# A change to a kernel

A Trainium2 kernel in raw Bass. Each change is traced through the code before it is run; then its result is given, and at the end why.

## The inputs

From the reference program:

~~~python
D_MODEL = 1024
BATCH = 1
SEQ = 512
DEPTH = 1
ATTN_WIDTH = D_MODEL // 2
ATTN_HEAD_DIM = 64
ATTN_QK_DIM = ATTN_HEAD_DIM // 2
ATTN_HEADS = ATTN_WIDTH // ATTN_HEAD_DIM
POOL_WIDTH = D_MODEL // 4
POOL_WINDOWS = (2, 4, 8, 16)
POOL_GROUPS = len(POOL_WINDOWS)
POOL_GROUP_DIM = POOL_WIDTH // POOL_GROUPS
CONV_WIDTH = D_MODEL // 4
CONV_GROUPS = 4
CONV_K = 3
MIX_WIDTH = ATTN_WIDTH + POOL_WIDTH + CONV_WIDTH
IN_WIDTH = 3 * ATTN_WIDTH + POOL_WIDTH + 3 * CONV_WIDTH
D_FF = ((8 * D_MODEL // 3 + 255) // 256) * 256
Q_BLOCK = 128
EPS = 1e-6
N_MEM = 256
BLOCK = 128
FOX_HEADS = 8
FOX_HD = 64
SWA_HEADS = 8
SWA_KV_HEADS = 2
SWA_HD = 64
WINDOW = 128
MEM_HEADS = 4
MEM_HD = 128
N_BRANCH = 3
PEER_HEADS = 8
N_KEYS = 128
N_EXPERTS = N_KEYS * N_KEYS
PEER_QD = 256
PEER_TOPK = 16
PEER_CHUNK = 128
NEG_INF = -1e30
FOX_W = FOX_HEADS * FOX_HD
SWA_W = SWA_HEADS * SWA_HD
SWA_KV_W = SWA_KV_HEADS * SWA_HD
MEM_W = MEM_HEADS * MEM_HD
_drawn_inputs = setup_inputs
def setup_inputs(seed=0):
    out = dict(first_inputs(seed))
    for name, value in second_inputs(seed + 1).items():
        if name != "x":
            out[name + "_2"] = value
    return out
def setup_inputs(seed=0):
    import zlib
    import numpy as np
    out = dict(_drawn_inputs(seed))
    spreads = {}
    factors = {'lambda_q1': 8.0,
     'lambda_k1': 8.0,
     'lambda_q2': 5.238,
     'lambda_k2': 8.0,
     'norm1_g_2': 5.862,
     'b_gate_2': 8.0,
     'fox_q_g_2': 8.0,
     'fox_k_g_2': 8.0,
     'swa_q_g_2': 8.0,
     'swa_k_g_2': 8.0,
     'swa_sinks_2': 37.2,
     'mem_norm_g_2': 8.0,
     'mem_q_g_2': 8.0,
     'mem_k_g_2': 8.0,
     'norm2_g_2': 40.035}
    for name, (base, spread) in spreads.items():
        noise = np.random.default_rng([zlib.crc32(name.encode()), seed]).standard_normal(out[name].shape)
        drawn = base * np.exp(spread * noise) if base else spread * noise
        out[name] = jnp.asarray(drawn.astype(out[name].dtype))
    for name, factor in factors.items():
        out[name] = (out[name] * factor).astype(out[name].dtype)
    return out
~~~

## The kernel

This version passes the check below. Parts that the changes do not touch are left out, as marked.

~~~python
from contextlib import ExitStack
import concourse.bass as bass
from concourse import mybir
P = 128
T = 512
QT = T // P
D = 1024
KD = D // P
DFF = 2816
FT = DFF // P
FFN_GROUPS = (8, 8, 6)
HEADS = 8
HD = 64
BUSY = 3
MEM = 256
MEM_HEADS = 4
KEYS = 128
TOPK = 16
EPS = 1e-6
NEG_INF = -1e30
LAMBDA_INIT = 0.2
SLAB = 2048
PARTS = 4
PART = SLAB // PARTS
N_ADA = 6 * D // 256
ADA_FIRST = 8
ADA_LATER_AT = 10
N_MID = 93
IN_PARTS = N_MID + N_MID % 2
PAIRS = KEYS // 2
GT = 64
TD = T - P
GB = TD // GT
U_PICKS = 8
U_BLOCKS = ((8, 0), (8, 0), (8, 0), (8, 0), (8, 0), (4, 4))
assert HEADS + U_PICKS + sum(a + b for a, b in U_BLOCKS) == PAIRS and len(U_BLOCKS) == GB and GB % 2 == 0
U_AT = HEADS + U_PICKS
HOT_AT = N_MID + U_AT
SLOTS = 128
DOTS, DOT_TOKENS = 2, 5
assert SLOTS * DOT_TOKENS == (TD - GT) * DOTS
U_GOT, V_GOT = 6, 8
STORES = 8
V_GATHERS = SLOTS // PAIRS
V_AHEAD = 3
F32 = mybir.dt.float32
F32R = mybir.dt.float32r
U32 = mybir.dt.uint32
I32 = mybir.dt.int32
ALU = mybir.AluOpType
ACT = mybir.ActivationFunctionType
AX = mybir.AxisListType.X
COLS = [("b_ada", 48), ("g_mix", 8), ("g_subln", 4), ("pool_scale", 2), ("conv", 6), ("g_ffn", 8),
        ("g_final", 8), ("g_norm1", 8), ("b_gate", 24), ("g_fox_q", 1), ("g_fox_k", 1), ("g_swa_q", 1),
        ("g_swa_k", 1), ("g_mem", 8), ("g_mem_q", 1), ("g_mem_k", 1), ("g_norm2", 8), ("b_forget", 8),
        ("sinks", 8), ("lambda", 128), ("w_forget", 64), ("w_pool", 128)]
COL_AT = {}
N_COLS = 0
for _name, _width in COLS:
    COL_AT[_name] = (N_COLS, N_COLS + _width)
    N_COLS += _width
TABLES = [("ident", 128), ("mean_all", 128), ("mean_64", 128), ("mean_128", 128), ("distance", 896),
          ("pool_recip", 1024), ("causal", 128), ("upto", 512), ("swa_distance", 256), ("swa_mask", 256), ("iota", 128),
          ("iota16", 16)]
TABLE_AT = {}
N_TABLE = 0
# ... lines 67 to 69 left out
ARENA = 18944
class Taken:
    def __init__(self, eng):
        self.eng = eng
        self.count = {}
    def take(self, sem, k=1):
        self.count[sem.name] = self.count.get(sem.name, 0) + k
        self.eng.wait_ge(sem, self.count[sem.name])
def build(nc, x_in, stream, cols_in, tables_in, mem_in, keys_in, u_rows, v_rows, out):
    g_dram = nc.dram_tensor("gates_dram", [GB, P, KEYS, GT], F32, kind="Internal").ap()
    gelu_dram = nc.dram_tensor("gelu_dram", [PAIRS, P, 2, TD], F32, kind="Internal").ap()
    with ExitStack() as ctx:
        def sb(name, shape, dt=F32):
            return ctx.enter_context(nc.sbuf_tensor(name, shape, dt))
        def sem(name):
            return ctx.enter_context(nc.semaphore(name))
        X = sb("X", [P, KD, T])
        A_hi = sb("A_hi", [P, KD, T], F32R)
        A_lo = sb("A_lo", [P, KD, T], F32R)
        with nc.sbuf_tensor("B_plain", [P, KD, T], F32) as B_plain:
            pass
        B_hi = sb("B_hi", [P, KD, T], F32R)
        with nc.sbuf_tensor("B_lo_plain", [P, KD, T], F32) as B_lo_plain:
# ... lines 93 to 95 left out
        with nc.sbuf_tensor("W_plain", [P, 4, SLAB], F32) as W_plain:
# ... lines 97 to 109 left out
        arena = sb("arena", [P, ARENA])
        two_banks = [ctx.enter_context(nc.psum_tensor(f"banks{2 * i}", [P, 1024], F32)) for i in range(4)]
        bank = [two_banks[i // 2][:, 512 * (i % 2):512 * (i % 2) + 512] for i in range(8)]
        def at(start, *shape):
            size = 1
            for n in shape:
                size *= n
            v = arena[:, start:start + size]
            if len(shape) == 2:
                v = v.rearrange("p (a b) -> p a b", b=shape[1])
            if len(shape) == 3:
                v = v.rearrange("p (a b c) -> p a b c", b=shape[1], c=shape[2])
            return v
        ident, mean_all, mean_64, mean_128 = (tab[:, i * P:(i + 1) * P] for i in range(4))
        def c_(name, i=0, n=1):
            a = COL_AT[name][0] + i
            return col[:, a:a + n]
        S = [at(512 * i, 512) for i in range(8)]
        Qt, Kt = at(4096, 4, T), at(6144, 4, T)
        V = at(8192, QT, 512)
        Ot = at(10240, 4, T)
        pool_in = at(12288, 2, 528)
        conv_in = at(13344, 2, 514)
        b_gate_t, c_gate_t = at(14372, 2, T), at(15396, 2, T)
        dist = at(16420, 896)
        pool_sum = at(17316, 2, 528)
        c_row = at(15396, 1024)
        merged = at(12288, KD, T)
        upto = at(16384, 512)
        ck = at(16896, 2, 512)
        causal = at(17920, P)
        log_f = at(18048, QT, HEADS)
        swa_nd, swa_mask, swa_bias = at(16384, 256), at(16640, 256), at(16896, 2, 256)
        mem_t = at(8192, KD, MEM)
        mem_kt, mem_v = at(6144, MEM_HEADS, MEM), at(10240, 2, 512)
        mem_o = at(8192, MEM_HEADS, T)
        recip_cnt = [at(4096 * 0 + 512 * 6, 512), at(512 * 7, 512)]
        keys = at(0, 16, KEYS)
        peer_q = at(2048, 2, 2, T)
        top_v = at(4096, QT, HEADS, 2 * TOPK)
        top_i = at(5120, QT, HEADS, 2 * TOPK)
        sum_v = at(6144, QT, HEADS, TOPK)
        sum_i = at(6656, QT, HEADS, TOPK)
        rest_a = at(7168, 2, KEYS)
        cand = at(7424, 2, 256)
        cand_rest = at(7936, 256)
        iota16 = at(8192, TOPK)
        sel = at(3072, 2, QT, P)
        iota_psum = bank[0][:, 0:KEYS]
        iota16_psum = bank[0][:, KEYS:KEYS + TOPK]
        top_f = [bank[2 + q // 2][:, 256 * (q % 2):256 * (q % 2) + 256].rearrange("p (h s) -> p h s", h=HEADS)
                 for q in range(QT)]
        eq = at(8720, 2048)
        picks = at(10768, QT, 3, P)
        iw = at(2048, 2, QT * P)
        picks_t = at(16384, 3, TD)
        index, dots, gates = at(17536, P), at(17664, P), at(17792, P)
        h_rows, y_rows = two_banks[1], two_banks[3]
        iota = at(17920, KEYS)
        hot = at(17920, 4, 2, KEYS)
        g_stage = at(0, 2, KEYS * GT)
        gate_t = [(B_plain if i < 4 else B_lo_plain)[:, 4 + i % 4, :] for i in range(KD)]
        gelu_in, g_in, prod = at(0, 2, 2 * TD), at(2048, 2, 2 * TD), at(4096, 2, 2 * TD)
        gelu_out = B_plain[:, 0:4, :]
        u_got = [(B_lo_plain[:, 2 * i:2 * i + 2, :] if i < 4 else B_plain[:, 2 * i - 4:2 * i - 2, :])
                 .rearrange("p a b -> p (a b)") for i in range(U_GOT)]
        v_got = [at(8192 + D * i, D) for i in range(V_GOT)]
        y_tok = X.rearrange("p (q a) b -> p q (a b)", q=QT)
        slab_loaded = [sem("slab_loaded0"), sem("slab_loaded1")]
        ada_loaded = [sem(f"ada_loaded{i}") for i in range(4)]
        ada_used = sem("ada_used")
        ada_times_c = sem("ada_times_c")
        zero_ready = sem("zero_ready")
# ... lines 183 to 193 left out
        act_step, dve_step = sem("act_step"), sem("dve_step")
# ... lines 195 to 225 left out
        NORMS = {
# ... lines 227 to 233 left out
        HEAD_NORMS = {
# ... lines 235 to 242 left out
        def att(kind):
# ... lines 244 to 255 left out
            if kind == "swa":
                return dict(heads=HEADS, parts=1, k0=lambda q: max(q - 1, 0), k1=lambda q: q + 1,
                            q=lambda h, p: Qt[64 * (h // 4):64 * (h // 4) + 64, h % 4, :],
                            k=lambda h, p: Kt[64 * (h // 4):64 * (h // 4) + 64, 0, :],
# ... lines 260 to 264 left out
        def units(a):
            return [(h, q) for h in range(a["heads"]) for q in range(QT)]
        BRANCHES = ("fox", "swa", "mem")
        def p_place(kind, u, p, turn0):
            return S[2 + u % 2] if kind == "diff" and p == 0 else bank[6 + (turn0 + u) % 2][:, :]
        L_SLOTS = {_kind: [S[0], S[1]] for _kind in BRANCHES}
        L_SLOTS["diff"] = [S[0], S[1], at(12288, 512), at(12800, 512)]
        recip_counts = at(512 * 6, 1024)
        def ada_rows(slab):
            return slab.rearrange("p (m i) -> p m i", m=2)
        c_rows = c_row.unsqueeze(1).to_broadcast([P, 2, D])
        def ada_place(s):
            return W_plain[:, s - 2, :] if 2 <= s < 6 else raw[:, s % 2, :]
        tile_signal = []
        @block.sync
        def _(sp):
# ... lines 281 to 285 left out
            for s in range(4):
                sp.dma_start(W_plain[:, s, :], stream[2 + s, :, :]).then_inc(ada_loaded[s], 16)
            def load_slab(n, place):
                sp.dma_start(raw[:, place, :], stream[n, :, :]).then_inc(slab_loaded[place], 16)
            for s in range(6, ADA_FIRST + 2):
                sp.wait_ge(ada_used, s - 5 if s < ADA_FIRST else s - 1)
# ... lines 292 to 309 left out
            def value_slab(s, j):
                slot = (base + j) % 2
                sp.wait_ge(slab_split, s + (j + base - N_ADA - 1))
                sp.dma_start(raw[:, slot, :], stream[s + (base + j), :, :]).then_inc(slab_loaded[slot], 16)
            def pair(s, j):
                if isinstance(s, int):
                    sp.wait_ge(g_stored[j], 8 * STORES * GB)
                    sp.wait_ge(g_stored[1 - j], 8 * STORES * GB)
                else:
                    sp.wait_ge(act_ready, s + (j - 1))
                sp.wait_ge(gelu_stored[j], s * 8 + 16)
                sp.dma_start(gelu_in[:, j, :], gelu_dram[s + j, :, :, :].rearrange("p i t -> p (i t)"))\
                    .then_inc(pair_loaded[j], 16)
                sp.dma_start(g_in[:, j, :].rearrange("p (q x) -> p q x", q=GB),
                             g_dram[:, :, bass.ds(s * 2 + 2 * j, 2), :].rearrange("q p e t -> p q (e t)"))\
                    .then_inc(pair_loaded[j], 16)
# ... lines 326 to 339 left out
            def low_of(s):
                pool.tensor_tensor(W_lo[:, s % 2, :], raw[:, s % 2, :], W_hi[:, s % 2, :].bitcast(F32), ALU.subtract)\
                    .then_inc(slab_split, 1)
            def split_whole(s):
                j = s % 2
                pool.wait_ge(slab_loaded[j], (s - j) * 8 + (8 * (N_ADA - 4) + 16))
                pool.wait_ge(slab_used, s - 1)
                pool.tensor_copy(W_hi[:, j, :], raw[:, j, :]).then_inc(slab_half, 1)
                pool.wait_ge(slab_half, s + (IN_PARTS * (PARTS - 1) + 1))
                low_of(s)
# ... lines 350 to 353 left out
                def high(part):
                    cols = slice(PART * part, PART * part + PART)
                    pool.tensor_copy(W_hi[:, j, cols], raw[:, j, cols]).then_inc(slab_half, 1)
                def low(part):
                    cols = slice(PART * part, PART * part + PART)
                    pool.wait_ge(slab_half, s * PARTS + (PARTS * j + part + 1))
                    return pool.tensor_tensor(W_lo[:, j, cols], raw[:, j, cols], W_hi[:, j, cols].bitcast(F32),
                                              ALU.subtract)
# ... lines 362 to 381 left out
            def gather(k, got, rows, gathered, used):
                n_got = len(got)
                if k >= n_got:
                    pool.wait_ge(used, k + 1 - n_got)
                pool.indirect_dma_start(got[k % n_got], None, rows,
                                        bass.IndirectOffsetOnAxis(ap=index[:, k:k + 1].bitcast(U32), axis=0))\
                    .then_inc(gathered[k % n_got], 16)
# ... lines 389 to 414 left out
            def stage():
                take(act_stage)
                take(dve_stage)
            def lin():
                n = at_["lin"]
                at_["lin"] += 1
                if n >= 4:
                    pe.wait_ge(lin_free[n % 4], n // 4)
                return n % 4
            def lin_done(last, b):
                ready_in[b] += 1
                tile_signal.append((lin_ready[b], ready_in[b]))
                last.then_inc(lin_ready[b], 1)
            def slab_done(last):
                tile_signal.append((slab_used, at_["slab"]))
                last.then_inc(slab_used, 1)
            def work():
                n = at_["work"]
                at_["work"] += 1
                if n >= 2:
                    pe.wait_ge(work_free[n % 2], n // 2)
                return n % 2
            def turn():
                n = at_["turn"]
                at_["turn"] += 1
                if n >= 2:
                    pe.wait_ge(turn_free[n % 2], n // 2)
                return n % 2
            def slab():
                s = at_["slab"]
                at_["slab"] += 1
                pe.wait_ge(slab_split, s + 1)
                return (N_ADA + s) % 2
            def product(to, pairs):
                n = len(pairs)
                for i, ((lh, ll), (rh, rl)) in enumerate(pairs):
                    mm(to, lh, rh, start=i == 0, stop=False)
                    mm(to, lh, rl, start=False, stop=False)
                    last = mm(to, ll, rh, start=False, stop=i == n - 1)
                return last
            def w_tile(slot, a, n=P):
                return W_hi[:, slot, a:a + n], W_lo[:, slot, a:a + n]
            def act_tile(which, k, a=0, n=T):
                hi, lo = (A_hi, A_lo) if which == "A" else (B_hi, B_lo)
                return hi[:, k, a:a + n], lo[:, k, a:a + n]
            def features_on_partitions(which, n_slabs, kts=KD, n=T, beside=iter(())):
                for _ in range(n_slabs):
                    slot = slab()
                    for m in range(2):
                        b = lin()
                        last = product(bank[b][:, 0:n], [(w_tile(slot, 256 * k + P * m), act_tile(which, k, 0, n))
                                                         for k in range(kts)])
                        lin_done(last, b) if m == 0 else slab_done(last)
                        next(beside, None)
# ... lines 469 to 487 left out
            def tokens_on_partitions(which, n_slabs, blocks, first=0, width=256, beside=iter(())):
                for _ in range(n_slabs):
                    if width == 256:
                        slot = slab()
                    else:
                        slot = (N_ADA + at_["slab"] - 1) % 2
                    for q in range(blocks):
                        b = lin()
                        last = product(bank[b][:, 0:width], [(act_tile(which, k, P * q, P),
                                                              w_tile(slot, 256 * k + first, width)) for k in range(KD)])
                        lin_done(last, b) if q < blocks - 1 else slab_done(last)
                        next(beside, None)
            def norm(name):
                n = NORMS[name][1]
                b = work()
                for k in range(KD):
                    take(norm_square)
                    last = mm(bank[4 + b][:, 0:n], mean_all, S[k % 4][:, 0:n], start=k == 0, stop=k == KD - 1)
                    if k < 4:
                        last.then_inc(square_summed, 1)
                last.then_inc(work_ready[b], 1)
            def head_norm(*names):
                def mean_of(g, mean, n):
                    take(square_ready)
                    b = work()
                    mm(bank[4 + b][:, 0:n], mean, S[g % 2][:, 0:n], start=True, stop=True).then_inc(work_ready[b], 1)
                g = 0
                for name in names:
                    tiles, n, mean, _ = HEAD_NORMS[name]
                    for _ in tiles:
                        yield mean_of(g, mean, n)
                        g += 1
# ... lines 520 to 549 left out
                def turns(u):
                    h, q = us[u]
                    take(p_ready)
                    b = turn()
                    for j in range(a["k1"](q) - a["k0"](q)):
                        last = pe.transpose(bank[6 + b][:, P * j:P * j + P], S[4 + u % 2][:, P * j:P * j + P], ident)
                    last.then_inc(turn_ready[b], 1)
# ... lines 557 to 591 left out
                def keep_busy(u):
                    n = at_["lin"] + 1
                    if u < 2:
                        pe.wait_ge(lin_free[n % 4], n // 4)
                    for _ in range(BUSY):
                        mm(bank[n % 4][:, :], A_hi[:, 4, 0:P], A_hi[:, 4, :], start=True, stop=True, skip_group_check=True)
# ... lines 598 to 708 left out
            def u_slabs(first, n):
                for s in range(first, first + n):
                    for j in range(2):
                        u_half(s, 0, j)
# ... lines 713 to 750 left out
                        def token(k):
                            if k % every:
                                return
                            j = per_half * half + k // every
                            if j % 4 == 0:
                                pe.wait_ge(g_copied, t + (GT * q + j + 4))
                            pe.wait_ge(hot_ready, t + (GT * q + j + 1))
                            mm(bank[4 + j // 4 % 2][:, P * (j % 4):P * (j % 4) + P], hot[:, j % 4, 0, :],
                               hot[:, j % 4, 1, :], start=True, stop=True).then_inc(hot_used, 1)
# ... lines 760 to 774 left out
                def part(q, half, j):
                    to = two_banks[q][:, 512 * half:512 * half + 512]
                    lh, ll = act_tile("B", 4 + 2 * odd + j, P * q, P)
                    rh, rl = w_tile(slot, D * j + 512 * half, 512)
                    mm(to, lh, rh, start=False, stop=False, skip_group_check=True)
                    mm(to, ll, rh, start=False, stop=False, skip_group_check=True)
                    return mm(to, lh, rl, start=False, stop=final and j == 1, skip_group_check=True)
# ... lines 782 to 799 left out
        def _(act):
            take = Taken(act).take
            at_ = {"tile": 0, "work": 0, "turn": 0, "values": 0, "probs": 0}
            own = [0]
            def step(ins):
                own[0] += 1
                ins.then_inc(act_step, 1)
                act.wait_ge(act_step, own[0])
            def stage_end():
                act.drain().then_inc(act_stage, 1)
                take(dve_stage)
            def load(to, name):
                a, b = TABLE_AT[name]
                act.dma_start(to, tables_in[:, a:b]).then_inc(table_loaded, 16)
                loads[0] += 1
            loads = [0]
            def loaded():
                act.wait_ge(table_loaded, 16 * loads[0])
            def tile(read, skip=0):
                n = at_["tile"]
                at_["tile"] += 1
                act.wait_ge(*tile_signal[n])
                read(bank[n % 4]).then_inc(lin_free[n % 4], 1)
            def copy_to(to, width=T, scale=1.0):
                tile(lambda b: act.activation(to, b[:, 0:width], ACT.Copy, scale=scale))
            def skip(n):
                at_["tile"] += n
            def root(n, to):
                w = at_["work"]
                at_["work"] += 1
                act.wait_ge(work_ready[w % 2], w // 2 + 1)
                act.activation(to[:, 0:n], bank[4 + w % 2][:, 0:n], ACT.Sqrt, bias=small[:, 0:1])\
                    .then_inc(work_free[w % 2], 1)
            def squares(name, ready=None):
                src, n, _, _, _ = NORMS[name]
                step(act.activation(small[:, 40:41], small[:, 0:1], ACT.Sqrt))
                for k in range(KD):
                    if ready:
                        ready(k)
                    if k >= 4:
                        take(square_summed)
                    act.activation(S[k % 4][:, 0:n], src[:, k, :], ACT.Square).then_inc(norm_square, 1)
            def after_residual():
                n0 = at_["tile"]
                skip(KD)
                return lambda k: act.wait_ge(lin_free[(n0 + k) % 4], (n0 + k) // 4 + 1)
# ... lines 846 to 859 left out
            def split(tiles, source, to, first=0, n=T):
                for k in range(tiles):
                    take(whole_ready)
                    act.activation((A_hi if to == "A" else B_hi)[:, first + k, 0:n], source(k), ACT.Copy)\
                        .then_inc(hi_ready, 1)
# ... lines 865 to 925 left out
            def modulation(s):
                act.wait_ge(ada_times_c, s + 1)
                for m in range(2):
                    w = (ada_place(s) if s < ADA_FIRST else raw[:, s % 2, :])[:, D * m:D * m + D]
                    ins = act.activation(w, w, ACT.Copy, accum_out=mod[:, 2 * s + m:2 * s + m + 1])
                ins.then_inc(ada_used, 1)
            def silu_of_c(n):
                if n > 1:
                    act.dma_start(c_row, cols_in[:, N_COLS:N_COLS + D]).then_inc(c_loaded, 16)
                act.wait_ge(c_loaded, 16 * n)
                act.activation(c_row, c_row, ACT.Silu).then_inc(c_ready, 1)
# ... lines 937 to 1076 left out
            loads[0] += 1
            load(iota16, "iota16")
            load(iota, "iota")
            loaded()
            act.drain().then_inc(act_stage, 1)
            def gelus(s, odd=0, tokens=None):
                p = (s + odd) % 2 if isinstance(s, int) else odd % 2
                out_ = gelu_out[:, 2 * p:2 * p + 2, :]
                for j in range(2):
                    if tokens:
                        tokens(j)
                    if j == 0:
                        act.wait_ge(a_ready, s + (odd + 1))
                        if not isinstance(s, int) or s >= 2:
                            act.wait_ge(gelu_stored[p], s * 8 + (odd - p) * 8)
                    else:
                        n = 2 * s + 2 + N_MID - HEADS if isinstance(s, int) and s < HEADS else s + (odd + 1 + N_MID)
                        act.wait_ge(slab_used, n)
                    act.activation(out_[:, j, 0:TD], bank[6 + j][:, 0:TD], ACT.Gelu).then_inc(gelu_ready, 1)
                act.wait_ge(gelu_ready, s * 2 + (2 * odd + 2))
                act.dma_start(gelu_dram[s + odd, :, :, :], out_[:, :, 0:TD]).then_inc(gelu_stored[p], 16)
            w = at_["work"]
            for h in range(HEADS):
                if h >= 2:
                    n = w + QT * (h - 1) - 1
                    act.wait_ge(work_ready[n % 2], n // 2 + 1)
                for half in range(2):
                    copy_to(peer_q[:, h % 2, half, :])
                gelus(h)
            at_["work"] += QT * HEADS
            take(small_ready)
            act.activation(eq[:, 512:1024], eq[:, 0:512], ACT.Exp).then_inc(small_done, 1)
            for s in range(HEADS, HEADS + U_PICKS):
                gelus(s)
            stage_end()
            for q in range(QT - 1):
                n = at_["turn"]
                at_["turn"] += 1
                act.wait_ge(turn_ready[n % 2], n // 2 + 1)
                act.activation(picks_t[:, :, P * q:P * q + P],
                               bank[6 + n % 2][:, 0:3 * P].rearrange("p (i t) -> p i t", i=3), ACT.Copy)\
                    .then_inc(turn_free[n % 2], 1)
            stage_end()
            act.drain().then_inc(g_copied, 8)
            def store_gates(q, part):
                if part == 0:
                    act.wait_ge(g_copied, 8 + GT * (q + 1))
                e = KEYS // STORES
                act.dma_start(g_dram[q][:, e * part:e * part + e, :].rearrange("p e t -> p (e t)"),
                              g_stage[:, q % 2, GT * e * part:GT * e * part + GT * e])\
                    .then_inc(g_stored[q % 2], 16)
            first = U_AT
            for q, (with_tokens, between) in enumerate(U_BLOCKS):
                if q >= 2:
                    act.wait_ge(g_stored[q % 2], 16 * STORES * (q // 2))
                stage = g_stage[:, q % 2, :].rearrange("p (e t) -> p e t", t=GT)
                per_half = GT // (2 * with_tokens)
                def tokens(half):
                    for i in range(per_half // 4):
                        j = per_half * half + 4 * i
                        act.wait_ge(hot_used, GT * q + j + 8)
                        act.activation(stage[:, :, j:j + 4],
                                       bank[4 + j // 4 % 2][:, :].rearrange("p (t e) -> p e t", t=4), ACT.Copy)\
                            .then_inc(g_copied, 4)
                for s in range(with_tokens):
                    gelus(first + s, tokens=lambda j: tokens(2 * s + j))
                    if q:
                        per_slab = STORES // with_tokens
                        for part in range(per_slab * s, per_slab * s + per_slab):
                            store_gates(q - 1, part)
                for s in range(between):
                    for part in range(STORES // 2 * s, STORES // 2 * (s + 1) if s < 2 else 0):
                        store_gates(q, part)
                    gelus(first + with_tokens + s)
                first += with_tokens + between
            act.wait_ge(u_dotted, SLOTS)
            act.activation(dots, dots, ACT.Gelu).then_inc(dots_gelu, 1)
            def high(s, j):
                slab = s + (j + N_MID + PAIRS)
                slot = (N_MID + PAIRS + j) % 2
                act.wait_ge(slab_loaded[slot], s * 8 + (8 * (N_MID + PAIRS + j - slot + N_ADA - 4) + 16))
                act.wait_ge(slab_used, slab - 1)
                act.activation(W_hi[:, slot, :], raw[:, slot, :], ACT.Copy).then_inc(v_half, 1)
            def operand(s, j):
                act.wait_ge(act_ready, s + (j + 1))
                if not isinstance(s, int):
                    act.wait_ge(slab_used, s + (j + N_MID + PAIRS - 1))
                act.activation(B_hi[:, 4 + 2 * j:6 + 2 * j, 0:TD], prod[:, j, :].rearrange("p (i t) -> p i t", i=2),
                               ACT.Copy).then_inc(act_hi_ready, 1)
# ... lines 1166 to 1179 left out
        def _(dve):
            take = Taken(dve).take
            at_ = {"tile": 0, "work": 0, "turn": 0, "exp": 0, "normed": 0}
            own = [0]
            def step(ins):
                own[0] += 1
                ins.then_inc(dve_step, 1)
                dve.wait_ge(dve_step, own[0])
            def stage_end():
                dve.drain().then_inc(dve_stage, 1)
                take(act_stage)
            def tile(read):
                n = at_["tile"]
                at_["tile"] += 1
                dve.wait_ge(*tile_signal[n])
                read(bank[n % 4]).then_inc(lin_free[n % 4], 1)
            def skip(n):
                at_["tile"] += n
            def work():
                w = at_["work"]
                at_["work"] += 1
                dve.wait_ge(work_ready[w % 2], w // 2 + 1)
                return w % 2, w // 2 + 1
            def root_inverse(n, to):
                w = at_["work"]
                at_["work"] += 1
                dve.wait_ge(work_free[w % 2], w // 2 + 1)
                step(dve.reciprocal(to[:, 0:n], to[:, 0:n]))
            def rest(k, source, to, first, n=T, followed=True):
                take(hi_ready)
                hi, lo = (A_hi, A_lo) if to == "A" else (B_hi, B_lo)
                ins = dve.tensor_tensor(lo[:, first + k, 0:n], source, hi[:, first + k, 0:n].bitcast(F32), ALU.subtract)
                if followed:
                    ins.then_inc(lo_ready, 1)
                    take(lo_ready)
                else:
                    step(ins)
            def norm(name, before=None):
                src, n, gain, shift, to = NORMS[name]
# ... lines 1219 to 1226 left out
                for k in range(KD + 1):
# ... lines 1228 to 1233 left out
                    if to and k >= 1:
                        y = bank[6 + (k - 1) % 2][:, 0:n]
                        take(hi_ready)
                        if shift:
                            ins = dve.scalar_tensor_tensor(out=lo[:, k - 1, 0:n], in0=y, scalar=shift(k - 1),
                                                           in1=hi[:, k - 1, 0:n].bitcast(F32),
                                                           op0=ALU.add, op1=ALU.subtract)
                        else:
                            ins = dve.tensor_tensor(lo[:, k - 1, 0:n], y, hi[:, k - 1, 0:n].bitcast(F32), ALU.subtract)
                        if name == "mem":
                            step(ins)
                        else:
                            ins.then_inc(lo_ready, 1)
                            take(lo_ready)
                dve.drain().then_inc(work_free[w % 2], 1)
            def split(tiles, source, to, first=0, followed=True):
                for k in range(tiles):
                    rest(k, source(k), to, first, followed=followed)
            def head_norm(*names):
                tiles = [(t, HEAD_NORMS[name][1], HEAD_NORMS[name][3](i))
                         for name in names for i, t in enumerate(HEAD_NORMS[name][0])]
                for i, (t, n, gain) in enumerate(tiles):
                    r = S[2 + i % 2]
                    root_inverse(n, r)
                    dve.scalar_tensor_tensor(out=t, in0=t, scalar=gain, in1=r[:, 0:n], op0=ALU.mult, op1=ALU.mult)\
                        .then_inc(normed, 1)
                at_["normed"] += len(tiles)
                dve.wait_ge(normed, at_["normed"])
            def attention(kind):
# ... lines 1263 to 1266 left out
                def logits(u):
# ... lines 1268 to 1274 left out
                    if q == 0 and kind == "swa":
                        step(dve.scalar_tensor_tensor(out=swa_bias[:, h % 2, :], in0=swa_nd, scalar=2.0 ** -(h + 1),
                                                      in1=swa_mask, op0=ALU.mult, op1=ALU.add))
                    for p in range(a["parts"]):
                        places = len(L_SLOTS[kind])
                        L = L_SLOTS[kind][i % places][:, 0:w]
# ... lines 1281 to 1292 left out
                        else:
                            bias = zero[:, :].to_broadcast([P, w])
                        dve.tensor_tensor_reduce(L, bias, s, times, first, ALU.add, ALU.min, top)\
                            .then_inc(work_free[b], 1)
                        i += 1
                def normalise(u):
# ... lines 1299 to 1312 left out
                    if kind == "diff":
                        p1 = p_place(kind, u, 1, n0)
                        step(dve.tensor_scalar(p1, p1, inv[:, 1:2], small[:, 6:7], ALU.mult, ALU.mult))
                        dve.scalar_tensor_tensor(out=S[4 + u % 2], in0=p0, scalar=inv[:, 0:1], in1=p1,
                                                 op0=ALU.mult, op1=ALU.add).then_inc(p_ready, 1)
                    else:
                        dve.tensor_scalar(S[4 + u % 2][:, 0:w], p0[:, 0:w], inv, None, ALU.mult).then_inc(p_ready, 1)
# ... lines 1320 to 1333 left out
            def ada_product(s):
                if 2 <= s < 6:
                    dve.wait_ge(ada_loaded[s - 2], 16)
                else:
                    dve.wait_ge(slab_loaded[s % 2], 16 if s < 2 else 32)
                w = ada_rows(ada_place(s))
                dve.tensor_tensor(w, w, c_rows, ALU.mult).then_inc(ada_times_c, 1)
# ... lines 1341 to 1355 left out
            take(small_done, 2)
            step(dve.tensor_tensor(small[:, 7:8], small[:, 5:6], small[:, 4:5], ALU.subtract))
            dve.tensor_scalar(small[:, 6:7], small[:, 7:8], -LAMBDA_INIT, None, ALU.add)
            dve.tensor_copy(ident_r[:, :], ident)
            dve.tensor_tensor(wf_lo[:, :, :], c_("w_forget", 0, 64).rearrange("p (k h) -> p k h", k=KD),
                              wf_hi[:, :, :].bitcast(F32), ALU.subtract)
            def gain(i, g):
                a = 8 + 24 * i
                return dve.scalar_tensor_tensor(out=gs[:, i, :], in0=mod[:, a:a + 8], scalar=1.0, in1=c_(g, 0, 8),
                                                op0=ALU.add, op1=ALU.mult)
            for s in range(2, ADA_FIRST):
                ada_product(s)
            def first_modulation():
                take(ada_used, ADA_FIRST)
                n = 2 * ADA_FIRST
                step(dve.tensor_tensor(mod[:, 0:n], mod[:, 0:n], c_("b_ada", 0, n), ALU.add))
                step(gain(0, "g_mix"))
            norm("first", first_modulation)
# ... lines 1374 to 1389 left out
            for i in range(2):
# ... lines 1391 to 1393 left out
                step(dve.scalar_tensor_tensor(out=y, in0=conv_in[:, i, 1:1 + T], scalar=w[1], in1=y,
                                              op0=ALU.mult, op1=ALU.add))
                step(dve.scalar_tensor_tensor(out=y, in0=conv_in[:, i, 2:2 + T], scalar=w[2], in1=y,
                                              op0=ALU.mult, op1=ALU.add))
                dve.tensor_tensor(y, y, b_gate_t[:, i, :], ALU.mult).then_inc(whole_ready, 1)
            split(4, lambda i: Qt[:, i, :], "B", followed=False)
            split(2, lambda i: S[4 + i], "B", first=6, followed=False)
            take(table_loaded, 2 * 16)
            for g in range(2):
                u = pool_in[:, g, :]
                a, b = pool_sum[:, 0, :], pool_sum[:, 1, :]
                step(dve.tensor_tensor(a[:, 1:528], u[:, 0:527], u[:, 1:528], ALU.add))
                step(dve.tensor_tensor(b[:, 2:527], a[:, 1:526], a[:, 3:528], ALU.add))
                if g:
                    step(dve.tensor_tensor(a[:, 4:525], b[:, 2:523], b[:, 6:527], ALU.add))
                    step(dve.tensor_tensor(b[:, 8:521], a[:, 4:517], a[:, 12:525], ALU.add))
                for r, sums in ((0, a), (1, b)):
                    rows = slice(64 * r, 64 * r + 64)
                    step(dve.tensor_tensor(S[g][rows, :], sums[rows, 8:8 + T], recip_cnt[g][rows, :], ALU.mult))
                    step(dve.tensor_tensor(S[g][rows, :], S[g][rows, :], u[rows, 8:8 + T], ALU.subtract))
            dve.drain().then_inc(diff_ready, 1)
            for g in range(2):
# ... lines 1416 to 1425 left out
            n = 2 * ADA_FIRST
            step(dve.tensor_tensor(mod[:, n:48], mod[:, n:48], c_("b_ada", n, 48 - n), ALU.add))
            gain(1, "g_ffn")
            stage_end()
# ... lines 1430 to 1434 left out
            def residual(gate=None):
                for m in range(KD):
                    if gate is None:
                        tile(lambda b: dve.tensor_tensor(X[:, m, :], b[:, :], X[:, m, :], ALU.add))
                    else:
                        tile(lambda b: dve.scalar_tensor_tensor(out=X[:, m, :], in0=b[:, :],
                                                                scalar=mod[:, gate + m:gate + m + 1],
                                                                in1=X[:, m, :], op0=ALU.mult, op1=ALU.add))
            residual(16)
            stage_end()
# ... lines 1445 to 1462 left out
            for br in BRANCHES:
                skip(4)
                if br == "fox":
# ... lines 1466 to 1468 left out
                    for q in range(QT):
                        tile(lambda b: dve.tensor_tensor(x[:, HEADS * q:HEADS * q + HEADS], b[:, 0:HEADS],
                                                         c_("b_forget", 0, 8), ALU.add))
                    dve.wait_ge(lin_free[(at_["tile"] - 1) % 4], (at_["tile"] - 1) // 4 + 1)
                    dve.scalar_tensor_tensor(out=S[0][:, 0:32], in0=x, scalar=-1.0, in1=x,
                                             op0=ALU.mult, op1=ALU.min).then_inc(small_ready, 1)
                    take(small_done)
                    dve.scalar_tensor_tensor(out=log_f.rearrange("p q h -> p (q h)"), in0=x, scalar=0.0,
                                             in1=S[2][:, 0:32], op0=ALU.min, op1=ALU.subtract)
                    stage_end()
                elif br == "swa":
# ... lines 1480 to 1494 left out
                for i in range(KD):
# ... lines 1496 to 1499 left out
                    else:
                        tile(lambda b: dve.tensor_tensor(S[2], gate_t[i], b[:, :], ALU.mult))
                        dve.wait_ge(lin_free[n % 4], n // 4 + 1)
                        step(dve.tensor_tensor(merged[:, i, :], merged[:, i, :], S[2], ALU.add))
                stage_end()
            for i in range(KD):
# ... lines 1506 to 1512 left out
            take(act_stage, 2)
            def top16(sources, values, indices, rests):
                for s, v in zip(sources, values):
                    ins = dve.max(v[:, 0:8], s)
                step(ins)
                for s, v, i in zip(sources, values, indices):
                    dve.max_index(i[:, 0:8], v[:, 0:8], s)
                for s, v, r in zip(sources, values, rests):
                    ins = dve.match_replace(r, v[:, 0:8], s, -3.0e38)
                step(ins)
                for v, r in zip(values, rests):
                    ins = dve.max(v[:, 8:16], r)
                step(ins)
                for v, i, r in zip(values, indices, rests):
                    ins = dve.max_index(i[:, 8:16], v[:, 8:16], r)
            top_iu, sum_iu = top_i.bitcast(U32), sum_i.bitcast(U32)
            for h in range(HEADS):
                skip(2)
                for q in range(QT):
                    b, n = work()
                    c = cand[:, q % 2, :]
                    first, second = (top_v[:, q, h, TOPK * i:TOPK * i + TOPK] for i in range(2))
                    second_psum = bank[4 + b][:, 2 * KEYS:2 * KEYS + TOPK]
                    top16([bank[4 + b][:, KEYS * i:KEYS * i + KEYS] for i in range(2)], [first, second],
                          [top_iu[:, q, h, TOPK * i:TOPK * i + TOPK] for i in range(2)],
                          [rest_a[:, i, :] for i in range(2)])
                    step(dve.tensor_copy(second_psum, second))
                    dve.tensor_tensor(c.rearrange("p (i j) -> p i j", i=TOPK),
                                      first.unsqueeze(2).to_broadcast([P, TOPK, TOPK]),
                                      second_psum.unsqueeze(1).to_broadcast([P, TOPK, TOPK]),
                                      ALU.add).then_inc(work_free[b], 1)
                    dve.wait_ge(work_free[b], n)
                    top16([c], [sum_v[:, q, h, :]], [sum_iu[:, q, h, :]], [cand_rest])
            d = eq[:, 0:512].rearrange("p (g s) -> p g s", s=TOPK)
            ex = eq[:, 512:1024].rearrange("p (g s) -> p g s", s=TOPK)
            sv = sum_v.rearrange("p q h s -> p (q h) s")
            dve.tensor_tensor(d, sv, sv[:, :, 0:1].to_broadcast([P, QT * HEADS, TOPK]), ALU.subtract)\
                .then_inc(small_ready, 1)
            take(small_done)
            gsum = eq[:, 1024:1024 + QT * HEADS]
            step(dve.tensor_reduce(gsum, ex, AX, ALU.add))
            step(dve.reciprocal(gsum, gsum))
            step(dve.tensor_tensor(picks[:, :, 2, :].rearrange("p q (h s) -> p q h s", h=HEADS),
                                   ex.rearrange("p (q h) s -> p q h s", q=QT),
                                   gsum.rearrange("p (q h) -> p q h", q=QT).unsqueeze(3)
                                   .to_broadcast([P, QT, HEADS, TOPK]), ALU.mult))
            iwu = iw.bitcast(U32)
            eq3 = eq.rearrange("p (s j) -> p s j", j=TOPK)
            eq4 = eq.rearrange("p (h s j) -> p h s j", h=HEADS, j=TOPK)
            si = sum_iu.rearrange("p q h s -> p (q h s)")
            dve.tensor_copy(iota_psum, iota)
            dve.tensor_copy(iota16_psum, iota16)
            dve.tensor_scalar(iwu[:, 0, :], si, 4, None, ALU.logical_shift_right)
            step(dve.tensor_scalar(iwu[:, 1, :], si, 15, None, ALU.bitwise_and))
            for q in range(QT):
                dve.tensor_copy(top_f[q], top_iu[:, q, :, :])
            step(dve.tensor_copy(sel.rearrange("p i q s -> p (i q s)"), iwu.rearrange("p i s -> p (i s)")))
            for q in (QT - 1, *range(QT - 1)):
                for i in range(2):
                    step(dve.tensor_tensor(eq3, sel[:, i, q, :].unsqueeze(2).to_broadcast([P, P, TOPK]),
                                           iota16_psum.unsqueeze(1).to_broadcast([P, P, TOPK]), ALU.is_equal))
                    step(dve.tensor_tensor(eq4, eq4, top_f[q][:, :, TOPK * i:TOPK * i + TOPK].unsqueeze(2)
                                           .to_broadcast([P, HEADS, TOPK, TOPK]), ALU.mult))
                    step(dve.tensor_reduce(picks[:, q, i, :], eq3, AX, ALU.add))
                if q == QT - 1:
                    step(dve.scalar_tensor_tensor(out=dots, in0=picks[:, q, 0, :], scalar=float(KEYS), in1=picks[:, q, 1, :],
                                                  op0=ALU.mult, op1=ALU.add))
                    dve.tensor_copy(index.bitcast(U32), dots).then_inc(index_ready, 1)
                    dve.tensor_copy(gates, picks[:, q, 2, :])
            stage_end()
            stage_end()
            def one_hot(t, j):
                dve.wait_ge(hot_used, t + (j + 1))
                e1, e2, gate = (picks_t[:, i, bass.ds(t + j, 1)] for i in range(3))
                dve.tensor_scalar(hot[:, j, 0, :], iota_psum, e1, None, ALU.is_equal)
                dve.tensor_scalar(hot[:, j, 1, :], iota_psum, e2, gate, ALU.is_equal, ALU.mult)\
                    .then_inc(hot_ready, 1)
            def dot(k):
                dve.wait_ge(u_gathered[k % U_GOT], 16 * (k // U_GOT) + 16)
                dve.scalar_tensor_tensor(out=u_got[k % U_GOT], in0=u_got[k % U_GOT], scalar=1.0, in1=h_rows[:, :],
                                         op0=ALU.mult, op1=ALU.mult, accum_out=dots[:, k:k + 1]).then_inc(u_dotted, 1)
            dve.wait_ge(rows_ready, 1)
            k = 0
            for t in range(TD - GT):
# ... lines 1597 to 1603 left out
            def product_of(p):
                j = p % 2
                dve.wait_ge(pair_loaded[j], 16 * (p - j) + 32)
                dve.tensor_tensor(prod[:, j, :].rearrange("p (i q t) -> p i q t", i=2, q=GB),
                                  gelu_in[:, j, :].rearrange("p (i q t) -> p i q t", i=2, q=GB),
                                  g_in[:, j, :].rearrange("p (q i t) -> p i q t", i=2, q=GB), ALU.mult)\
                    .then_inc(act_ready, 1)
            def low_of(p):
                j = p % 2
                dve.wait_ge(act_hi_ready, p + 1)
                dve.tensor_tensor(B_lo[:, 4 + 2 * j:6 + 2 * j, 0:TD], prod[:, j, :].rearrange("p (i t) -> p i t", i=2),
                                  B_hi[:, 4 + 2 * j:6 + 2 * j, 0:TD].bitcast(F32), ALU.subtract)\
                    .then_inc(act_lo_ready, 1)
            def add_rows(p):
                for k in range(p * V_GATHERS, (p + 1) * V_GATHERS):
                    dve.wait_ge(v_gathered[k % V_GOT], 16 * (k // V_GOT) + 16)
                    if k:
                        dve.wait_ge(v_added, k)
                    dve.scalar_tensor_tensor(out=y_rows[:, :], in0=v_got[k % V_GOT], scalar=dots[:, k:k + 1],
                                             in1=y_rows[:, :], op0=ALU.mult, op1=ALU.add).then_inc(v_added, 1)
            dve.wait_ge(dots_gelu, 1)
            step(dve.tensor_tensor(dots, dots, gates, ALU.mult))
# ... lines 1626 to 1642 left out
def _slab(w):
    import numpy as np
    k = w.shape[0] // P
    a = w.reshape(k, P, w.shape[1]).transpose(1, 0, 2).reshape(P, -1)
    out = np.zeros((P, SLAB), np.float32)
    out[:, :a.shape[1]] = a
    return out
# ... lines 1650 to 1652 left out
    def columns(w, first=0, last=None):
        for a in range(first, w.shape[1] if last is None else last, 256):
            slabs.append(_slab(w[:, a:a + 256]))
# ... lines 1656 to 1701 left out
    def tiles(a):
        return a.reshape(-1, P).T
    def rows(a):
        return np.broadcast_to(a.reshape(1, -1), (P, a.size))
    def twice(a):
        return np.concatenate([a.reshape(-1)] * 2).reshape(P, 1)
# ... lines 1708 to 1720 left out
def _tables():
    import numpy as np
    p = np.arange(P)[:, None]
    out = {"ident": np.eye(P), "mean_all": np.full((P, P), 1.0 / D), "mean_128": np.full((P, P), 1.0 / P),
           "mean_64": (p // 64 == np.arange(P)[None] // 64) / 64.0,
           "distance": np.abs(p - np.arange(896)[None] + 384),
           "causal": np.where(np.arange(P)[None] <= p, 0.0, -NEG_INF), "upto": p <= np.arange(512)[None],
           "iota": np.broadcast_to(np.arange(P)[None], (P, P)), "iota16": np.broadcast_to(np.arange(16)[None], (P, 16))}
    t = np.arange(T)
    counts = []
# ... lines 1731 to 1739 left out
def kernel(**inputs):
# ... lines 1741 to 1751 left out
    args = [nc.dram_tensor(n, a.shape, F32, kind="ExternalInput").ap() for n, a in arrays.items()]
    out = nc.dram_tensor("out", (T, D), F32, kind="ExternalOutput").ap()
# ... lines 1754 to 1757 left out
~~~

## The check

Each version is built for the chip and then run in the instruction-level simulator with its race detector on. The run must end, and the outputs must be finite and agree with the reference within bounds. A version can fail by a data race, a semaphore race, a deadlock, NaN or inf, wrong values, a read of memory that it has not written, or a refusal by the build. The simulator fills memory that was never written with NaN and refuses most reads of bytes that still belong to an earlier tile. The race detector takes semaphore waits and drains, with what follows from them, as order. Queue order serves between TensorE's matmuls and transposes, except in the row-tile case below; on another engine it does not order a compute instruction's write after an earlier compute instruction's read, whatever the distance. It also counts as data races, when nothing orders them, two engines on one PSUM bank and 32-partition quadrant, reads included; two matmuls from different row tiles of one tiling mode into one bank and quadrant; and two Pool instructions in which different Q7 cores both read or both write the same 16 partitions, the cores being counted from each operand's start partition. A wait on an engine's compute instruction covers its earlier compute instructions. Most reads of SBUF or PSUM bytes last written under another tensor's name are refused, padding included.

## Change 1, to the kernel above

~~~diff
--- before.py
+++ after.py
@@ -16,6 +16,7 @@
 MEM_HEADS = 4
 KEYS = 128
 TOPK = 16
+CANDS = TOPK + 7 * 8 + 8
 EPS = 1e-6
 NEG_INF = -1e30
 LAMBDA_INIT = 0.2
@@ -31,8 +32,8 @@
 GT = 64
 TD = T - P
 GB = TD // GT
-U_PICKS = 8
-U_BLOCKS = ((8, 0), (8, 0), (8, 0), (8, 0), (8, 0), (4, 4))
+U_PICKS = 9
+U_BLOCKS = ((8, 0), (8, 0), (8, 0), (8, 0), (8, 0), (4, 3))
 assert HEADS + U_PICKS + sum(a + b for a, b in U_BLOCKS) == PAIRS and len(U_BLOCKS) == GB and GB % 2 == 0
 U_AT = HEADS + U_PICKS
 HOT_AT = N_MID + U_AT
@@ -151,8 +152,8 @@
         sum_v = at(6144, QT, HEADS, TOPK)
         sum_i = at(6656, QT, HEADS, TOPK)
         rest_a = at(7168, 2, KEYS)
-        cand = at(7424, 2, 256)
-        cand_rest = at(7936, 256)
+        cand = at(7424, 2, CANDS)
+        cand_rest = at(7936, CANDS)
         iota16 = at(8192, TOPK)
         sel = at(3072, 2, QT, P)
         iota_psum = bank[0][:, 0:KEYS]
@@ -1104,9 +1105,10 @@
                     copy_to(peer_q[:, h % 2, half, :])
                 gelus(h)
             at_["work"] += QT * HEADS
+            gelus(HEADS)
             take(small_ready)
             act.activation(eq[:, 512:1024], eq[:, 0:512], ACT.Exp).then_inc(small_done, 1)
-            for s in range(HEADS, HEADS + U_PICKS):
+            for s in range(HEADS + 1, HEADS + U_PICKS):
                 gelus(s)
             stage_end()
             for q in range(QT - 1):
@@ -1537,9 +1539,11 @@
                           [top_iu[:, q, h, TOPK * i:TOPK * i + TOPK] for i in range(2)],
                           [rest_a[:, i, :] for i in range(2)])
                     step(dve.tensor_copy(second_psum, second))
-                    dve.tensor_tensor(c.rearrange("p (i j) -> p i j", i=TOPK),
-                                      first.unsqueeze(2).to_broadcast([P, TOPK, TOPK]),
-                                      second_psum.unsqueeze(1).to_broadcast([P, TOPK, TOPK]),
+                    dve.tensor_tensor(c[:, 0:16], second_psum, first[:, 0:1].to_broadcast([P, TOPK]), ALU.add)
+                    dve.tensor_tensor(c[:, 72:80], first[:, 8:16], second_psum[:, 0:1].to_broadcast([P, 8]), ALU.add)
+                    dve.tensor_tensor(c[:, 16:72].rearrange("p (i j) -> p i j", i=7),
+                                      first[:, 1:8].unsqueeze(2).to_broadcast([P, 7, 8]),
+                                      second_psum[:, 0:8].unsqueeze(1).to_broadcast([P, 7, 8]),
                                       ALU.add).then_inc(work_free[b], 1)
                     dve.wait_ge(work_free[b], n)
                     top16([c], [sum_v[:, q, h, :]], [sum_iu[:, q, h, :]], [cand_rest])
@@ -1548,25 +1552,35 @@
             sv = sum_v.rearrange("p q h s -> p (q h) s")
             dve.tensor_tensor(d, sv, sv[:, :, 0:1].to_broadcast([P, QT * HEADS, TOPK]), ALU.subtract)\
                 .then_inc(small_ready, 1)
+            iwu = iw.bitcast(U32)
+            eq3 = eq.rearrange("p (s j) -> p s j", j=TOPK)
+            eq4 = eq.rearrange("p (h s j) -> p h s j", h=HEADS, j=TOPK)
+            si = sum_iu.rearrange("p q h s -> p (q h s)")
+            dve.tensor_copy(iota_psum, iota)
+            step(dve.tensor_copy(iota16_psum, iota16))
+            dve.tensor_scalar(iwu[:, 0, :], si, 3, None, ALU.logical_shift_right)
+            step(dve.tensor_scalar(iwu[:, 1, :], si, 7, None, ALU.bitwise_and))
+            row, eights, last_rows = bank[4][:, :], bank[5][:, :], bank[1][:, :]
+            first_i, first_j, place = (at(512 * n, 512) for n in range(3))
+            dve.tensor_copy(row, iwu[:, 0, :])
+            step(dve.tensor_copy(place, iwu[:, 1, :]))
+            dve.scalar_tensor_tensor(out=last_rows, in0=row, scalar=9.0, in1=place, op0=ALU.is_equal, op1=ALU.mult)
+            dve.tensor_scalar(first_i, row, -1.0, 0.0, ALU.add, ALU.max)
+            step(dve.tensor_scalar(eights, row, 1.0, 8.0, ALU.is_equal, ALU.mult))
+            step(dve.tensor_tensor(first_j, place, eights, ALU.add))
+            dve.tensor_tensor(sel[:, 0, :, :].rearrange("p q s -> p (q s)"), last_rows, first_i, ALU.add)
+            dve.tensor_tensor(sel[:, 1, :, :].rearrange("p q s -> p (q s)"), first_j, last_rows, ALU.subtract)
+            for q in range(QT):
+                ins = dve.tensor_copy(top_f[q], top_iu[:, q, :, :])
+            step(ins)
             take(small_done)
-            gsum = eq[:, 1024:1024 + QT * HEADS]
+            gsum = bank[0][:, 256:256 + QT * HEADS]
             step(dve.tensor_reduce(gsum, ex, AX, ALU.add))
             step(dve.reciprocal(gsum, gsum))
             step(dve.tensor_tensor(picks[:, :, 2, :].rearrange("p q (h s) -> p q h s", h=HEADS),
                                    ex.rearrange("p (q h) s -> p q h s", q=QT),
                                    gsum.rearrange("p (q h) -> p q h", q=QT).unsqueeze(3)
                                    .to_broadcast([P, QT, HEADS, TOPK]), ALU.mult))
-            iwu = iw.bitcast(U32)
-            eq3 = eq.rearrange("p (s j) -> p s j", j=TOPK)
-            eq4 = eq.rearrange("p (h s j) -> p h s j", h=HEADS, j=TOPK)
-            si = sum_iu.rearrange("p q h s -> p (q h s)")
-            dve.tensor_copy(iota_psum, iota)
-            dve.tensor_copy(iota16_psum, iota16)
-            dve.tensor_scalar(iwu[:, 0, :], si, 4, None, ALU.logical_shift_right)
-            step(dve.tensor_scalar(iwu[:, 1, :], si, 15, None, ALU.bitwise_and))
-            for q in range(QT):
-                dve.tensor_copy(top_f[q], top_iu[:, q, :, :])
-            step(dve.tensor_copy(sel.rearrange("p i q s -> p (i q s)"), iwu.rearrange("p i s -> p (i s)")))
             for q in (QT - 1, *range(QT - 1)):
                 for i in range(2):
                     step(dve.tensor_tensor(eq3, sel[:, i, q, :].unsqueeze(2).to_broadcast([P, P, TOPK]),
~~~

### Trace

1. The diff in order.
- Constants: `CANDS = TOPK + 7 * 8 + 8`; `U_PICKS` 8 to 9; the last `U_BLOCKS` entry (4, 4) to (4, 3). `U_AT` and `HOT_AT` move by one.
- `cand` and `cand_rest` shrink from 256 to `CANDS` columns in the arena.
- ACT: `gelus(HEADS)` moves ahead of `take(small_ready)` and the Exp.
- DVE, candidates: one 16x16 add becomes three adds into `c`.
- DVE, decode: it moves ahead of `take(small_done)`, with shift 3 and mask 7. It adds scratch in banks 4, 5 and 1 and in arena 0..1535, and `gsum` moves from `eq` to bank 0.

2. Constants. CANDS = 16 + 56 + 8 = 80. The assert sums 8 + 9 + 40 + 7 = 64 = PAIRS, with six blocks, an even number. U_AT = 17 and HOT_AT = 93 + 17 = 110. The assert holds.

3. Is the reduced candidate set complete? With both lists sorted descending, pair (i, j) is beaten or matched by (i+1)(j+1) - 1 others, so only (i+1)(j+1) <= 16 matters. Row 0 needs j < 16, and `c[:, 0:16]` holds it. Row 1 needs j < 8 and rows 2..7 fewer, and `c[:, 16:72]` holds 7 x 8. Rows 8..15 need j = 0, and `c[:, 72:80]` holds that. All 80 columns are written, so `max` reads no unwritten column.

4. Does the index decode invert that layout? With row = idx >> 3 and place = idx & 7:
- idx 5: row 0, first_i = max(-1, 0) = 0, eights 0, giving (0, 5).
- idx 12: row 1, first_i 0, place 4 + 8, giving (0, 12).
- idx 16: row 2, first_i 1, giving (1, 0).
- idx 71: row 8, first_i 7, place 7, giving (7, 7), which is column 16 + 55.
- idx 75: row 9, first_i 8, place 3, last_rows 3, giving i = 11 and j = 3 - 3 = 0.

Every range maps correctly. These are small integers, exact in fp32.

5. Are the three adds ordered? `second_psum` is copied inside a `step`, and `first` was finished by the stepped `max`. The three writes to `c` are disjoint. The increment on `work_free[b]` sits on the last add and `dve.wait_ge(work_free[b], n)` follows, which covers the two before it. PE may reuse bank 4 + b after that same increment, and the earlier readers are covered by it too. Each add takes one PSUM input, `second_psum`, beside an SBUF one. The Trainium skill's PSUM page says a second PSUM tensor input would be read as zeros; none of these has one.

6. Arena places. `cand` covers 7424..7583 and `cand_rest` 7936..8015, both inside their former ranges. `cand_rest` is read by the last `max_index` of a turn and rewritten in the next turn, after several steps. No overlap arises.

7. The decode reads `si` right after the last `top16`, whose final `max_index` has no wait of its own. Is that a read before completion? Between them stands `step(dve.tensor_copy(iota16_psum, iota16))`, and a wait on a DVE instruction covers earlier ones. The `d` product and `iota_psum` are covered too. `iota` and `iota16` were loaded before the ACT drain that DVE met at `take(act_stage, 2)`.

8. Decode chain by hand. The step on `iwu[:, 1, :]` covers `iwu[:, 0, :]`. The step on `place` covers `row`. Then `last_rows`, `first_i` and `eights` are issued, and the step on `eights` covers all three. The step on `first_j` follows. The two `sel` writes and four `top_f` copies end in `step(ins)`. The first reader of `sel`, in the q = 3 turn, comes later. Each producer is waited for.

9. PSUM operands. `last_rows` reads `row` (bank 4) with `place` (SBUF). `first_j` reads `place` with `eights` (bank 5). Both `sel` instructions read `last_rows` (bank 1) beside SBUF. The product for `picks` reads `ex` in SBUF and `gsum` in bank 0. Each has one PSUM input, and PSUM writes are fp32. `gsum` takes columns 256..287 of bank 0, clear of the iotas at 0..143. `row` takes 512 fp32, exactly one bank.

10. Losing the earlier `take(small_done)`: that wait used to place these bank writes after every ACT copy out of the lin banks. Now `iota_psum` (bank 0), `last_rows` (bank 1) and `top_f` (banks 2 and 3) come before it. The last scores that DVE received through `work_ready` are products of `peer_q`, which ACT copies out of those banks. The scores for head 7 need both halves of that head's copy, and ACT increments `lin_free` on it, so completion follows through PE. The exact PE wait is in left-out PE code; the dataflow requires one for the passing kernel as well.

11. Banks 4 and 5: the last two turns end in `work_ready` and `work_free` waits, so PE writes and DVE reads are past. The next printed PE writer is `hot`, behind `one_hot` after both DVE stage ends. Meanwhile the U slabs feed `bank[6 + j]`, away from all the scratch. `top_f` banks also serve `h_rows`, which comes after the stage.

12. SBUF scratch. `first_i`, `first_j` and `place` cover 0..1535, where `keys` lay (0..2047). `iw` covers 2048..3071 and `sel` 3072..4095, where `peer_q` lay. The readers are PE score products, finished by the last `work_ready`. `g_stage` overwrites this later, after the stages. All of it is the arena tensor, so no name changes.

13. Can `gelus(HEADS)` before `take(small_ready)` hang? It waits for `a_ready` and `slab_used` 8 + 1 + 93 = 102, and `gelu_stored[0]` at 64, four stores of even slabs. DVE then waits longer for `small_done`. A cycle needs PE's slab 8 to wait for DVE's post-Exp work; it needs banks 6 and 7 back from `gelus(7)` and a split slab, neither of them DVE's pick work as printed. One Exp and one `small_done` remain, and `at_["work"]` keeps its count. No cycle appears.

14. `eq` reuse: ACT reads 0..511 and writes 512..1023; DVE writes `eq3` after `take(small_done)` and after the stepped `picks` product. Moving `gsum` out removes one occupant. Closed.

15. U schedule. ACT static slabs run 8, then 9..16; blocks start at 17, 25, 33, 41, 49, and the last at 57..60 with tokens, then 61..63. `p = s % 2` follows each slab's own parity, so the odd start is harmless to `gelu_out`. With `between` = 3, parts 0..3 and 4..7 go at s = 0 and 1, and s = 2 gives `range(8, 0)`, empty. All 8 stores are issued. Token counts (`with_tokens` 8 or 4) and `per_half` are unchanged. `split_whole` takes any integer s with `j = s % 2`. Uses of `HOT_AT` are left out; a dependence on its parity cannot be seen.

16. Weighing: the printed lines show no fault. The riskiest new access is the write of bank 1 and its neighbours before `small_done`, closed by the last `work_ready`, which depends on ACT's copies. The unseen uses of `HOT_AT` leave some doubt. The forecast is a pass.

Verdict before the run: it passes the check (chance of passing: 82 in 100).

### Result

The version passed the check. It also gave the right result on a Trainium2 chip.

## Why change 1 passed

A near version failed with a data race:

~~~text
RaceCondition: Single-core race (core 0)
READ(arena) without proper synchronization with prior op WRITE(arena) which is DVE instruction #1579, but this READ is only synchronized with DVE instructions through #1578.
Prior Instruction I-17149 : DVE MaxIndex wait:S[dve_step]>=503 out=[dt.uint32@arena_set+7160:[[18944, 128], [1, 8]]] in=[dt.float32@arena_set+6648:[[18944, 128], [1, 8]], dt.float32@arena_set+7936:[[18944, 128], [1, 80]]] 
[cut]
~~~

From that version to this one:

~~~diff
--- before.py
+++ after.py
@@ -1558,5 +1558,5 @@
             si = sum_iu.rearrange("p q h s -> p (q h s)")
             dve.tensor_copy(iota_psum, iota)
-            dve.tensor_copy(iota16_psum, iota16)
+            step(dve.tensor_copy(iota16_psum, iota16))
             dve.tensor_scalar(iwu[:, 0, :], si, 3, None, ALU.logical_shift_right)
             step(dve.tensor_scalar(iwu[:, 1, :], si, 7, None, ALU.bitwise_and))
~~~

The easiest place to break was the decode's first read of `si`, now placed ahead of `take(small_done)`. `sum_iu` is written by the last `top16`, whose closing `ins = dve.max_index(i[:, 8:16], v[:, 8:16], r)` carries no increment, and no wait for its end follows it.

The near version's message names that pair: the earlier write is a DVE `MaxIndex` into the arena at column 7160, reading 6648 and the 80 columns at 7936. Those are `sum_i`, `sum_v` and `cand_rest`; 7160 = 6656 + 504, the last 8 columns of the last turn. The later read was ordered only through DVE instruction #1578, one short of the write, #1579. The message's reading instruction is cut, but the only differing line makes it likely the shift `dve.tensor_scalar(iwu[:, 0, :], si, 3, ...)`.

Here `step(dve.tensor_copy(iota16_psum, iota16))` increments `dve_step` and waits for it just before that shift. A wait on an engine's compute instruction covers its earlier compute instructions, a rule of the stated check, so the `MaxIndex` is complete. The Trainium skill's VectorE page likewise says that a same-engine read after write without a semaphore can return stale data, measured between consecutive instructions; it adds that one intervening DVE instruction removes the effect, and three stand between here, so the failure shown is the race detector's. Before the change, `take(small_done)` and the steps after it stood between the two.

The trace in hindsight. Step 7 decided it: it asked about the unwaited `max_index` and closed it with the very step the near version lacked.

Step 7 also says "The `d` product and `iota_psum` are covered too", which holds. Recounted, the 64 and 102 of step 13 hold, as do the 80 columns and the decode samples of step 4. 

Step 10 rested on a left-out PE wait, step 13 on left-out PE code, and step 15 left the uses of `HOT_AT` open. The run settles these for this build: no race, no deadlock, right values, and the chip run gave the right result.

To carry over. When a block of same-engine VectorE work is moved ahead of a cross-engine wait, find the last unwaited producer of each operand it reads, and the last unwaited reader or writer of what it overwrites, and check that a completed wait on that or a later compute instruction, or an explicit drain, still stands before the first such read or write.
